# A change to a kernel

A Trainium2 kernel in raw Bass for eight cores. Each change is traced through the code before it is run; then its result is given, and at the end why.

## The inputs

From the reference program:

~~~python
D_MODEL = 1024
BATCH = 8
SEQ = 4096
DEPTH = 1
EPS = 1e-6
D_FF = 2816
CONV_CH = D_MODEL
CONV_WIDTH = 31
HEAD_DIM = 64
N_Q_HEADS = 16
N_KV_HEADS = 4
GROUP = N_Q_HEADS // N_KV_HEADS
WINDOW = 128
BLOCK = WINDOW
N_BUCKETS = 32
MAX_DISTANCE = 128
Q_W = N_Q_HEADS * HEAD_DIM
KV_W = N_KV_HEADS * HEAD_DIM
SPLITS = (2 * CONV_CH, Q_W, KV_W, KV_W, D_MODEL, D_MODEL)
IN_W = sum(SPLITS)
kernel_name = "hybrid_conformer_conv_swa_sink_macaron"
def setup_inputs(seed: int = 0) -> dict:
    key = jax.random.key(seed)
    ks = jax.random.split(key, 24)
    f32 = jnp.float32
    def w(k, shape, fan_in):
        return jax.random.normal(k, shape, f32) * (fan_in ** -0.5)
    def gain(k, n):
        return jnp.ones((n,), f32) + 0.01 * jax.random.normal(k, (n,), f32)
    return {
        "x": jax.random.normal(ks[0], (BATCH, SEQ, D_MODEL), f32),
        "ffn1_norm": gain(ks[1], D_MODEL),
        "ffn1_w_in": w(ks[2], (D_MODEL, 2 * D_FF), D_MODEL),
        "ffn1_w_out": w(ks[3], (D_FF, D_MODEL), D_FF),
        "mix_norm": gain(ks[4], D_MODEL),
        "w_in": w(ks[5], (D_MODEL, IN_W), D_MODEL),
        "conv_dw_kernel": w(ks[6], (CONV_WIDTH, CONV_CH), CONV_WIDTH),
        "conv_dw_bias": 0.01 * jax.random.normal(ks[7], (CONV_CH,), f32),
        "conv_ln_g": gain(ks[8], CONV_CH),
        "conv_ln_b": 0.01 * jax.random.normal(ks[9], (CONV_CH,), f32),
        "conv_w_proj": w(ks[10], (CONV_CH, D_MODEL), CONV_CH),
        "q_norm": gain(ks[11], HEAD_DIM),
        "k_norm": gain(ks[12], HEAD_DIM),
        "attn_sinks": jax.random.normal(ks[13], (N_Q_HEADS,), f32),
        "rel_bias": 0.1 * jax.random.normal(ks[14], (N_BUCKETS, N_Q_HEADS), f32),
        "attn_w_o": w(ks[15], (Q_W, D_MODEL), Q_W),
        "w_out": w(ks[16], (D_MODEL, D_MODEL), D_MODEL),
        "ffn2_norm": gain(ks[17], D_MODEL),
        "ffn2_w_in": w(ks[18], (D_MODEL, 2 * D_FF), D_MODEL),
        "ffn2_w_out": w(ks[19], (D_FF, D_MODEL), D_FF),
    }
~~~

## The kernel

This version passes the check below. Parts that the changes do not touch are left out, as marked.

~~~python
import math
from contextlib import ExitStack
import numpy as np
import concourse.bass as bass
import concourse.mybir as mybir
from concourse.bass_utils import run_bass_kernel_spmd
F32 = mybir.dt.float32
BF16 = mybir.dt.bfloat16
AF = mybir.ActivationFunctionType
ALU = mybir.AluOpType
S = 4096
D = 1024
DFF = 2816
FC = DFF // 128
KC = D // 128
EPS = 1e-6
CW = 31
T = 512
NT = S // T
QS = [(0, 6), (6, 12), (12, 17), (17, 22)]
NSLOT = 11
KB = 1024
FIRST = """p00 p01 t00 p02 t01 p03 t02 p10 t03 u00 p11 p12 u01 p13 t10 t11 t12 t13 u10 u11 u02 p20 u12 p21 t20 u03 p22 u13 t21 p23 u04 t22 u14
           t23 u20 p30 u05 t30 u21 p31 p32 u15 t31 u22 t32 p33 u23 u24 t33 u25 u30 u31 u32 u33 u34 u35"""
def ffn_steps(k):
    steps = []
    pend = None
    for s in range(2):
        for q, (f0, f1) in enumerate(QS):
            if k == 0 and s == 0 and q == 0:
                for w in FIRST.split():
                    i, n = int(w[1]), int(w[2])
                    steps.append(({"p": "pre", "t": "turn", "u": "up"}[w[0]], 0, 0, i, n))
                steps += [("down", 0, 0, i, 0) for i in range(4)]
                continue
            for i in range(4):
                steps += [("up", s, q, i, f) for f in range(f0, f1)]
                if pend is not None:
                    steps.append(pend)
                pend = ("down", s, q, i, 0)
    steps.append(pend)
    return steps
def norms_after(s, q, i):
    jobs = []
    if q == 3:
        jobs.append(("fin", s, i))
        if s == 0 and i > 0:
            jobs.append(("mk", 1, i - 1))
    if (s, q, i) == (1, 0, 0):
        jobs.append(("mk", 1, 3))
    return jobs
def conv_steps():
    def mix(one, other):
        out = []
        for n in range(max(len(one), len(other))):
            out += one[n:n + 1] + other[n:n + 1]
        return out
    def four(what, s, c):
        return [(what, s, c, i) for i in range(4)]
    seq = four("glu", 0, 0) + four("gate", 0, 0)
    for c in range(1, 8):
        seq += four("glu", 0, c) + mix(four("gate", 0, c), four("conv", 0, c - 1))
    seq += mix(four("glu", 1, 0), four("conv", 0, 7))
    seq += mix(four("gate", 1, 0), [("ln", 0, 0, 2), ("ln", 0, 2, 4)])
    seq += mix(four("glu", 1, 1), [("ln", 0, 4, 5), ("ln", 0, 5, 6)])
    seq += mix(four("gate", 1, 1), [("ln", 0, 6, 8), ("ln", 0, 8, 10)])
    seq += mix(four("glu", 1, 2), [("ln", 0, 10, 11), ("ln", 0, 11, 12)])
    seq += mix(four("gate", 1, 2), [("ln", 0, 12, 14), ("ln", 0, 14, 16)])
    convs = [("conv", 1, c, G) for c in range(8) for G in range(4)]
    ahead = [1, 1, 1, 2, 1, 2, 1, 2, 1, 2, 1, 2, 1, 1, 2, 1, 1, 2, 1, 1]
    for n in range(20):
        seq.append(("glu", 1, 3 + n // 4, n % 4))
        for _ in range(ahead[n]):
            seq.append(convs.pop(0))
    seq += mix(four("gate", 1, 3), convs)
    for k in range(4):
        seq += mix(four("gate", 1, 4 + k), [("ln", 1, 4 * k, 4 * k + 2), ("ln", 1, 4 * k + 2, 4 * k + 4)])
    return seq
def att_steps():
    fill = [
# ... lines 81 to 88 left out
    ]
    steps = [("q", 0, 8), ("q", 0, 0), ("b", 0, 8), ("q", 0, 1), ("b", 0, 0), ("v", 0, 0), ("v", 0, 1), ("b", 0, 1), ("q", 0, 2),
             ("q", 0, 3), ("b", 0, 2), ("q", 0, 9), ("b", 0, 3), ("q", 0, 4), ("b", 0, 9), ("q", 0, 5), ("b", 0, 4), ("q", 0, 6),
             ("b", 0, 5), ("q", 0, 7), ("b", 0, 6), ("v", 0, 2), ("b", 0, 7), ("v", 0, 3)]
    last = None
    for t in range(NT):
        for k in range(8):
            steps.append(("sc", t, k))
            for part in range(2):
                for w in fill[k][part].split():
                    if w[0] in "qbv" and t + 1 < NT:
                        steps.append((w[0], t + 1, int(w[1:])))
                    back = t - 2 if w[0] == "o" and k == 0 else t - 1
                    if w[0] in "mo" and back >= 0:
                        steps.append((w[0], back, 2 * int(w[1]) + int(w[2])))
                if part == 0 and last is not None:
                    steps.append(("av",) + last)
            last = (t, k)
    steps.append(("av",) + last)
    steps += [("o", NT - 2, x) for x in range(4, 8)]
    tail_m = [("m", NT - 1, x) for x in range(16)]
    tail_o = [("o", NT - 1, x) for x in range(8)]
    return steps, tail_m, tail_o
def build():
    nc = bass.Bass("TRN2", target_bir_lowering=False, dynamic_dma_scratch_size=8192)
    es = ExitStack()
    def din(name, shape, dtype=F32):
        return nc.dram_tensor(name, shape, dtype, kind="ExternalInput").ap()
    def scr(name, shape, dtype):
        return nc.dram_tensor(name, shape, dtype).ap()
    x_d = din("x", [S, D])
    wu_d = [din("w1u", [FC, 128, 2048])]
    wd_d = [din("w1d", [FC, 128, D])]
    wu_d.append(din("w2u", [FC, 128, 2048]))
    wd_d.append(din("w2d", [FC, 128, D]))
    wb_d = din("wb", [16, 128, 2048])
    wq_d = din("wq", [6, 128, 2048])
# ... lines 126 to 139 left out
    out_d = nc.dram_tensor("out", [S, D], F32, kind="ExternalOutput").ap()
# ... lines 141 to 148 left out
    def buf(name, kb, shape, dtype):
        off = base + int(kb * KB)
        n = int(np.prod(shape)) * (4 if dtype == F32 else 2)
        assert off % 64 == 0 and off + n <= nc.sbuf_usable_end, (name, off + n)
        return nc.alloc_sbuf_tensor_at(name, [128] + list(shape), dtype, offset=off)
    gA = buf("gA", 0, [D], F32)
    gB = buf("gB", 4, [D], F32)
    xb = [buf("x%d" % i, 8 + 4 * i, [D], F32) for i in range(16)]
    hA = [buf("hA%d" % i, 72 + 8 * i, [KC, T], BF16) for i in range(4)]
    hid = [buf("hid%d" % i, [104, 110, 198][i], [6, T], BF16) for i in range(3)]
# ... lines 159 to 161 left out
    ident = buf("ident", 170, [128], BF16)
    xnA = [buf("xnA%d" % i, 182 + 2 * i, [D], BF16) for i in range(4)]
    xnH = [buf("xnH%d" % i, 206 + 2 * i, [D], BF16) for i in range(4)]
    tfA = [[buf("tfA%d_%d" % (k, i), o, [T], F32) for i, o in enumerate(offs)]
           for k, offs in enumerate(([190, 192, 194, 196], [194, 196, 204, 206]))]
    junkA = buf("junkA", 204, [D], BF16)
    hs = [hA, [hA[3], hA[1], hA[0], hA[2]]]
    hidr = [hid, [hid[2], hid[1], hid[0]]]
# ... lines 170 to 183 left out
    EB = [buf("EB%d" % i, 194 + 6 * i, [3, T], F32) for i in range(2)]
# ... lines 185 to 189 left out
    wQ = [buf("wQ%d" % i, [116, 120, 124, 128, 144, 148][i], [KC, 256], BF16) for i in range(6)]
    sq = [buf("sq%d" % i, 160 + i, [T], BF16) for i in range(3)]
    rs = [buf("rs%d" % i, 163 + 2 * i, [T], F32) for i in range(3)]
    et = [buf("et%d" % i, 169 + 3 * i, [3, T], BF16) for i in range(2)]
# ... lines 194 to 215 left out
    ps = es.enter_context(nc.psum_tensor("ps", [128, 8, 512], F32))
    def sem(name):
        return es.enter_context(nc.semaphore("s_" + name))
    def sems(name, n):
        return [sem("%s%d" % (name, i)) for i in range(n)]
    tp_done, upa_done, upb_done, dn_done = sem("tp"), sem("upa"), sem("upb"), sem("dn")
    glug_done, glua_done, gate_done, conv_done = sem("glug"), sem("glua"), sem("gate"), sem("conv")
# ... lines 223 to 225 left out
    expd, qsq, rln, rsq, dln, den = [sem(n) for n in ("expd", "qsq", "rln", "rsq", "dln", "den")]
    hdve, mul, res, rsd, xnd = sem("hdve"), sem("mul"), sem("res"), sem("rsd"), sem("xnd")
    glud, cevd, std, agd, rvd, n1d, lnd, cst = [sem(n) for n in ("glud", "cevd", "std", "agd", "rvd", "n1d", "lnd", "cst")]
    qnd, vbd, mrg, dadd, od, ores = [sem(n) for n in ("qnd", "vbd", "mrg", "dadd", "od", "ores")]
    toepd, ptd, mgd, pcst, epd, vpd = [sem(n) for n in ("toepd", "ptd", "mgd", "pcst", "epd", "vpd")]
    x_dma, wu_dma, wd_dma = sems("x", 16), sems("wu", NSLOT), sems("wd", NSLOT)
    xo_dma, xt_dma = sems("xo", 4), sems("xt", 4)
    hB_dma, wG_dma, wS_dma, kk_dma = sems("hB", 5), sems("wG", 4), sems("wS", 3), sems("kk", 2)
    zo_dma, zi_dma, sig_dma, so_dma = sems("zo", 2), sems("zi", 4), sems("sig", 6), sems("so", 7)
    hM_dma, wQ_dma, wM_dma, wO_dma = sems("hM", 2), sem("wQ"), sem("wM"), sem("wO")
    cact_dma, sg_dma, xM_dma, xo3_dma = sems("cact", 2), sems("sgl", 6), sems("xM", 5), sems("xo3", 2)
    eb_dma = sem("eb")
    cast_dma, gain_dma, const_dma, ln_dma = [sem(n) for n in ("cast", "gain", "const", "ln")]
    F = [ffn_steps(0), ffn_steps(1)]
    UP, DN = {}, {}
    for k in range(2):
        for what, s, q, i, f in F[k]:
            if what == "up":
                UP[k, s, i, f] = len(UP) + 1
            elif what == "down":
                DN[k, s, q, i] = 8 * (len(DN) + 1)
    HIDPREV = {}
    for k in range(2):
        order = [(s, q, i) for s in range(2) for q in range(4) for i in range(4)]
        ring = [-1 if k == 0 and u == 0 else (u - 1 if k == 0 and u < 4 else (u - 4 if k == 0 else u) % 3) for u in range(32)]
        for u, key in enumerate(order):
            old = [v for v in range(u) if ring[v] == ring[u]]
            HIDPREV[(k,) + key] = (ring[u], DN[(k,) + order[old[-1]]] if old else 0)
    NRM = {}
    for i in range(4):
        for tb in range(4):
            NRM["st", 0, i, tb] = len(NRM) + 1
    for what, s, q, i, f in F[0]:
        if what == "down":
            for tag, s1, i1 in norms_after(s, q, i):
                for tb in range(4):
                    NRM[tag, s1, i1, tb] = len(NRM) + 1
    CONV = conv_steps()
    ACTN, TFFREE, SIG = {}, [], {}
    last_of = [None] * 6
    for what, s, c, i in CONV:
        for j in range({"glu": 1, "gate": 2}.get(what, 0)):
            n = len(TFFREE)
            TFFREE.append(last_of[n % 6])
            g = (8 * s + c) * 4 + i
            if what == "glu":
                ACTN["glu", g] = n
                last_of[n % 6] = (glud, g + 1)
            else:
                ACTN["gate", 2 * g + j] = n
                SIG[n % 6] = SIG.get(n % 6, 0) + 16
                SIG["tile", 4 * s + i, 2 * c + j] = (n % 6, SIG[n % 6])
                last_of[n % 6] = (sig_dma[n % 6], SIG[n % 6])
    ATT, TAIL_M, TAIL_O = att_steps()
    MIX = ATT + F[1][:2] + TAIL_M + F[1][2:4] + TAIL_O + F[1][4:]
    RUN = {"sc": 0.5, "av": 1.0, "q": 1.75, "b": 0.3, "v": 0.9, "m": 1.75, "o": 1.75}
    STAY = {"sc": 2.8, "av": 4.5, "q": 7.0, "b": 1.2, "v": 1.5, "m": 1.5, "o": 1.5}
    NUM, BK, cnt, now, until = {}, {}, {}, 0.0, [0.0] * 8
    for st in MIX:
        if st[0] in ("up", "down"):
            continue
        cnt[st[0]] = cnt.get(st[0], 0) + 1
        NUM[st] = cnt[st[0]]
        if st[0] in "mo" and st[1] == NT - 1:
            BK[st] = [4 + (cnt["m"] + cnt.get("o", 0)) % 4]
            continue
        BK[st] = sorted(range(8), key=lambda b: until[b])[:{"sc": 4, "av": 2}.get(st[0], 1)]
        now = max([now] + [until[b] for b in BK[st]]) + RUN[st[0]]
# ... lines 294 to 297 left out
    for t in range(NT):
        for tb in range(4):
            NRM["op", t, tb] = len(NRM) + 1
    XM, used = {}, [0] * 5
    for t in range(NT):
        for tb in range(4):
# ... lines 304 to 306 left out
    def wait_all(e, some, value):
        for s_ in some:
            e.wait_ge(s_, value)
    def conv_out(e):
        for sl in range(7):
            e.wait_ge(so_dma[sl], 16 * ((6 if sl == 0 else 5 if sl < 3 else 0) + (3 if sl < 2 else 2)))
    def tensor(e):
        held = {}
        def room(b):
            if b in held:
                e.wait_ge(*held[b])
        def mm8(out, lhs, rhs, n=KC):
            for j in range(n):
                inst = e.matmul(out, lhs(j), rhs(j), start=j == 0, stop=j == n - 1)
            return inst
        def turn(i, tb):
            m = 4 * i + tb
            for q in range(2):
                b = 4 + 2 * q + tb % 2
                room(b)
                e.wait_ge(xnd, m + 1)
                for k in range(4):
                    inst = e.matmul(ps[:, b, 128 * k:128 * k + 128], xnA[m % 4][:, 512 * q + 128 * k:512 * q + 128 * k + 128], ident[:],
                                    start=True, stop=True)
                inst.then_inc(tp_done, 1)
                held[b] = ((hact, hdve)[q], m + 1)
        def ffn(k, steps):
            for what, s, q, i, f in steps:
                f0, f1 = QS[q]
                if what == "turn":
                    turn(i, f)
                elif what == "up":
                    n, sl, h = UP[k, s, i, f], slots[k][f % NSLOT], hs[k][i]
                    if f == 0 and k == 1:
                        e.wait_ge(xt_dma[i], 64 + 16 * (s + 1))
                    elif f == 0 and s == 0:
                        e.wait_ge(hact, 4 * i + 4)
                        e.wait_ge(hdve, 4 * i + 4)
                    elif f == 0:
                        wait_all(e, xt_dma, 16 * (i + 1))
                    if i == 0:
                        e.wait_ge(wu_dma[sl], 16 * (4 * k + 2 * s + f // NSLOT + 1))
                    for b, c0, done, free in (((n - 1) % 2, 0, upa_done, silu), (2 + (n - 1) % 2, 128, upb_done, mul)):
                        room(b)
                        mm8(ps[:, b, :], lambda kc: wup[sl][:, kc, c0:c0 + 128], lambda kc: h[:, kc, :]).then_inc(done, 1)
                        held[b] = (free, n)
                elif what == "down":
                    r = HIDPREV[k, s, q, i][0]
                    hd = hidX if r < 0 else hidr[k][r]
                    e.wait_ge(mul, UP[k, s, i, f1 - 1])
                    if i == 0:
                        for f in range(f0, f1):
                            e.wait_ge(wd_dma[slots[k][f % NSLOT]], 16 * (4 * k + 2 * s + f // NSLOT + 1))
                    for tb in range(4):
                        for hf in range(2):
                            n = DN[k, s, q, i] - 7 + 2 * tb + hf
                            b = 4 + (n - 1) % 4
                            room(b)
                            mm8(ps[:, b, :], lambda j: hd[:, j, 128 * tb:128 * tb + 128],
                                lambda j: wdn[slots[k][(f0 + j) % NSLOT]][:, 512 * hf:512 * hf + 512], f1 - f0).then_inc(dn_done, 1)
                            held[b] = (res, n)
        e.wait_ge(cast_dma, 16)
        ffn(0, F[0])
        for what, s, c, i in CONV:
# ... lines 371 to 410 left out
        for st in MIX:
            what, t, u = st[:3]
            if what in ("up", "down"):
                ffn(1, [st])
                continue
            n, bk = NUM[st], BK[st]
            for b in bk:
# ... lines 418 to 426 left out
            elif what == "b":
                e.wait_ge(qsq, n)
                e.matmul(ps[:, bk[0], :], bones[:], sq[(n - 1) % 3][:], start=True, stop=True).then_inc(b_done, 1)
                held[bk[0]] = (rln, n)
            elif what == "v":
# ... lines 432 to 454 left out
            elif what == "av":
# ... lines 456 to 460 left out
                def lhs(w, i, k, rr):
                    return ones[rr, :] if w else vb[rr, k, 64 * (2 * p + i):64 * (2 * p + i) + 64]
                for w in range(2):
                    for hf in range(lo, 2):
                        for i in range(2):
                            e.matmul(ps[64 * i:64 * i + 64, bk[hf], 256 * w:256 * w + 256], lhs(w, i, keys[hf], slice(None)),
                                     p_[:, i, 256 * hf:256 * hf + 256], start=w == 0, stop=w == 1 and hf not in rows)
                for w in range(2):
                    for i in range(2):
# ... lines 470 to 495 left out
    def scalar(e):
        def square(x, junk, n):
            if n > 16:
                e.wait_ge(xnd, n - 16)
            if n > 1:
                e.wait_ge(sqd, n - 1)
            e.activation(out=junk, in_=x, func=AF.Square, scale=1.0 / 32, accum_out=ssum[:, (n - 1) % 16:(n - 1) % 16 + 1]).then_inc(sqd, 1)
        def turn(i, tb):
            e.wait_ge(tp_done, 2 * (4 * i + tb) + 1)
            e.activation(out=hs[0][i][:, 0:4, 128 * tb:128 * tb + 128], in_=ps[:, 4 + tb % 2, :].rearrange("p (k t) -> p k t", k=4),
                         func=AF.Copy).then_inc(hact, 1)
        def ffn(k, steps):
            for what, s, q, i, f in steps:
                if what == "pre":
                    e.wait_ge(x_dma[4 * i + f], 16)
                    square(xb[4 * i + f][:], junkA[:], 4 * i + f + 1)
                elif what == "turn":
                    turn(i, f)
                elif what == "up":
                    n = UP[k, s, i, f]
                    e.wait_ge(upa_done, n)
                    if k == 1 and n == UP[1, 0, 0, 0]:
                        e.wait_ge(ptd, 3 * 64)
                    if n > 4:
                        e.wait_ge(mul, n - 4)
                    e.activation(out=tfA[k][(n - 1) % 4][:], in_=ps[:, (n - 1) % 2, :], func=AF.Silu).then_inc(silu, 1)
                elif what == "down" and k == 0:
                    for tag, s1, i1 in norms_after(s, q, i):
                        for tb in range(4):
                            b = 4 * i1 + tb
                            if tag == "fin":
                                e.wait_ge(res, DN[k, s, q, i] - 6 + 2 * tb)
                            else:
                                e.wait_ge(x_dma[b], 48)
                            square(xb[b][:], junkA[:], NRM[tag, s1, i1, tb])
        ffn(0, F[0])
        wait_all(e, xo_dma, 16 * 8)
        for what, s, c, i in CONV:
            g = 8 * s + c
            if what == "glu":
                n = ACTN["glu", 4 * g + i]
                e.wait_ge(glug_done, 4 * g + i + 1)
                if TFFREE[n]:
                    e.wait_ge(*TFFREE[n])
                e.activation(out=tfB[n % 6][:], in_=ps[:, n % 3, :], func=AF.Tanh, scale=0.5).then_inc(tanh, 1)
            elif what == "gate":
                for j in range(2):
                    n = ACTN["gate", 2 * (4 * g + i) + j]
                    e.wait_ge(gate_done, 2 * (4 * g + i) + j + 1)
                    if TFFREE[n]:
                        e.wait_ge(*TFFREE[n])
                    e.activation(out=tfB[n % 6][:], in_=ps[:, n % 3, :], func=AF.Tanh, scale=0.5).then_inc(tanh, 1)
                if (g, i) == (7, 3):
                    e.wait_ge(eb_dma, 32)
                    for j in range(2):
                        for k in range(3):
                            e.activation(out=EB[j][:, k, :], in_=EB[j][:, k, :], func=AF.Exp).then_inc(ebx, 1)
                    e.wait_ge(const_dma, 48)
                    e.activation(out=snk[:], in_=snk[:], func=AF.Exp).then_inc(ebx, 1)
            elif what == "ln":
# ... lines 556 to 563 left out
        for idx, st in enumerate(MIX):
# ... lines 565 to 572 left out
            elif late[0] == "o" and late[2] % 2:
# ... lines 574 to 576 left out
                if m > 1:
                    e.wait_ge(xo3_dma[m % 2], 16 * (m // 2))
                square(xM[XM[t, tb][0]][:], xnM[m % 2][:], NRM["op", t, tb])
            what, t, u = st[:3]
            if what in ("up", "down"):
                ffn(1, [st])
            elif what == "q":
                n = NUM[st]
                e.wait_ge(q_done, n)
                if n > 3:
                    e.wait_ge(b_done, n - 3)
                e.activation(out=sq[(n - 1) % 3][:], in_=ps[:, BK[st][0], :], func=AF.Square).then_inc(qsq, 1)
            elif what == "b":
                n = NUM[st]
# ... lines 591 to 601 left out
                e_ = et[(n - 1) % 2]
                e.wait_ge(sc_done, n)
                if n == 1:
                    conv_out(e)
                if n > 2:
                    e.wait_ge(ptd, 3 * (n - 2))
                for i in range(2):
                    e.activation(out=e_[:, i, 256 * lo:T], in_=ps[:, bk[i], 256 * lo:T], func=AF.Exp).then_inc(expd, 1)
                for i in range(2):
                    e.activation(out=e_[mp, 2, 256 * i:256 * i + 256], in_=ps[mp, bk[2 + i], 0:256], func=AF.Exp).then_inc(expd, 1)
    def vector(e):
        def normed(x, gain, out, n):
            e.wait_ge(rsd, n)
            c = slice((n - 1) % 16, (n - 1) % 16 + 1)
            e.scalar_tensor_tensor(out=out, in0=x, scalar=rstd[:, c], in1=gain, op0=ALU.mult, op1=ALU.mult).then_inc(xnd, 1)
        def turn(i, tb):
            e.wait_ge(tp_done, 2 * (4 * i + tb) + 2)
            e.tensor_copy(out=hs[0][i][:, 4:8, 128 * tb:128 * tb + 128],
                          in_=ps[:, 6 + tb % 2, :].rearrange("p (k t) -> p k t", k=4)).then_inc(hdve, 1)
        def ffn(k, steps):
            for what, s, q, i, f in steps:
                f0, f1 = QS[q]
                if what == "pre":
                    m = 4 * i + f
                    if m > 3:
                        e.wait_ge(tp_done, 2 * (m - 3))
                    normed(xb[m][:], gA[:], xnA[m % 4][:], m + 1)
                elif what == "turn":
                    turn(i, f)
                elif what == "up":
                    n = UP[k, s, i, f]
                    r, freed = HIDPREV[k, s, q, i]
                    hd = hidX if r < 0 else hidr[k][r]
                    e.wait_ge(upb_done, n)
                    e.wait_ge(silu, n)
                    if f == f0 and freed:
                        e.wait_ge(dn_done, freed)
                    e.tensor_tensor(out=hd[:, f - f0, :], in0=ps[:, 2 + (n - 1) % 2, :], in1=tfA[k][(n - 1) % 4][:], op=ALU.mult).then_inc(mul, 1)
                elif what == "down":
                    jobs = norms_after(s, q, i) if k == 0 else []
                    fin = jobs and jobs[0][0] == "fin"
                    def store_norm(tb):
                        n, m = NRM["fin", s, i, tb], 16 * s + 4 * i + tb
                        if m > 3:
                            e.wait_ge(xo_dma[m % 4], 16 * (m // 4))
                        if m == 0:
                            e.wait_ge(const_dma, 48)
                        normed(xb[4 * i + tb][:], gB[:], xnA[m % 4][:], n)
                    for tb in range(4):
                        xt = xb[4 * i + tb]
                        if q == 0:
                            e.wait_ge(x_dma[4 * i + tb], 16 + 32 * s + 64 * k)
                        for hf in range(2):
                            n = DN[k, s, q, i] - 7 + 2 * tb + hf
                            e.wait_ge(dn_done, n)
                            if q:
                                e.wait_ge(res, DN[k, s, q - 1, i] - 7 + 2 * tb + hf)
                            xv = xt[:, 512 * hf:512 * hf + 512]
                            e.scalar_tensor_tensor(out=xv, in0=ps[:, 4 + (n - 1) % 4, :], scalar=0.5, in1=xv, op0=ALU.mult, op1=ALU.add).then_inc(res, 1)
                        if fin and tb:
                            store_norm(tb - 1)
                    if fin:
                        e.wait_ge(res, DN[k, s, q, i])
                        store_norm(3)
                    for tag, s1, i1 in jobs:
                        if tag == "mk":
                            for tb in range(4):
                                m = 4 * i1 + tb
                                if m > 3:
                                    e.wait_ge(xt_dma[m % 4], 16 * (m // 4))
                                normed(xb[m][:], gA[:], xnH[m % 4][:], NRM["mk", s1, i1, tb])
        e.wait_ge(gain_dma, 16)
        ffn(0, F[0][:F[0].index(("up", 0, 1, 2, 6))])
        e.wait_ge(pcst, 3)
        e.memset(bones[0:64, 0:64], 1.0).then_inc(cst, 1)
        e.memset(bones[64:128, 64:128], 1.0).then_inc(cst, 1)
        e.wait_ge(const_dma, 48)
        e.tensor_scalar_mul(out=qkg[:, 1:2], in0=qkg[:, 1:2], scalar1=8.0).then_inc(cst, 1)
        ffn(0, F[0][F[0].index(("up", 0, 1, 2, 6)):])
        def stats(s, r, j):
            e.wait_ge(cevd, 32 * s + 16 + 16 * j)
            if j == 0 and s == 1:
                e.wait_ge(agd, r + 1)
            e.bn_stats(out=bst[r][:, 6 * j:6 * j + 6], in_=y[:, r, 512 * j:512 * j + 512]).then_inc(std, 1)
        n_ln = 0
        for what, s, c, i in CONV:
            g = 8 * s + c
            if what == "glu":
                zf, n = zfm[c % 2], ACTN["glu", 4 * g + i]
                if g > 1 and i == 0:
                    e.wait_ge(zo_dma[c % 2], 16 * (g // 2))
                e.wait_ge(tanh, n + 1)
# ... lines 694 to 696 left out
            elif what == "conv":
                n, ch = 4 * g + i, 128 * c + 32 * i
                if n == 0:
                    wait_all(e, x_dma, 64)
                    e.wait_ge(ln_dma, 48)
                    e.tensor_scalar_mul(out=cbias[:], in0=cbias[:], scalar1=2.0).then_inc(cst, 1)
# ... lines 703 to 732 left out
        for idx, st in enumerate(MIX):
# ... lines 734 to 750 left out
            late = MIX[idx - 6] if idx > 5 else ("",)
            if late[0] != "o" or late[1] == NT - 1:
                late = MIX[idx - 3] if idx > 2 and MIX[idx - 3][1] == NT - 1 else ("",)
            if late[0] == "o" and late[2] % 2:
                t, tb = late[1], late[2] // 2
                n = NRM["op", t, tb]
                if (t, tb) == (0, 0):
                    e.wait_ge(gain_dma, 32)
                normed(xM[XM[t, tb][0]][:], gC[:], xnM[(4 * t + tb) % 2][:], n)
            what, t, u = st[:3]
            if what in ("up", "down"):
                ffn(1, [st])
            elif what == "v":
# ... lines 764 to 783 left out
                if hf == 0:
                    e.wait_ge(xM_dma[kx], 16 * (2 * use + 1))
                xv = xM[kx][:, 512 * hf:512 * hf + 512]
                e.scalar_tensor_tensor(out=xv, in0=ps[:, BK[st][0], :], scalar=0.5, in1=xv, op0=ALU.mult, op1=ALU.add).then_inc(ores, 1)
    def gpsimd(e):
        def load_up(k, s, f):
            sl = slots[k][f % NSLOT]
            e.dma_start(out=wup[sl][:], in_=wu_d[k][f].rearrange("p (k n) -> p k n", n=256)).then_inc(wu_dma[sl], 16)
        def load_dn(k, s, f):
            sl = slots[k][f % NSLOT]
            e.dma_start(out=wdn[sl][:], in_=wd_d[k][f]).then_inc(wd_dma[sl], 16)
        def rsqrt(n):
            e.wait_ge(sqd, n)
            c = slice((n - 1) % 16, (n - 1) % 16 + 1)
            e.tensor_scalar(out=ssum[:, c], in0=ssum[:, c], scalar1=EPS, scalar2=None, op0=ALU.add).then_inc(epd, 1)
            e.wait_ge(epd, n)
            e.tensor_tensor(out=rstd[:, c], in0=ssum[:, c], in1=mh[:, 0:1], op=ALU.pow).then_inc(rsd, 1)
        def after(s, f):
            return (s, f + NSLOT) if f < NSLOT else (s + 1, f - NSLOT)
        def ffn(k, steps):
            for what, s, q, i, f in steps:
                f0, f1 = QS[q]
                if what == "up" and i == 3 and after(s, f)[0] < 2 and (s, q) != (0, 3):
                    e.wait_ge(upb_done, UP[k, s, i, f])
                    load_up(k, *after(s, f))
                elif what == "down":
                    if i == 3 and after(s, f0)[0] < 2 and (s, q) != (0, 3):
                        e.wait_ge(dn_done, DN[k, s, q, i])
                        for f in range(f0, f1):
                            if after(s, f)[0] < 2:
                                load_dn(k, *after(s, f))
                    for tag, s1, i1 in norms_after(s, q, i) if k == 0 else []:
                        for tb in range(4):
                            rsqrt(NRM[tag, s1, i1, tb])
                    if (s, q, i) == (1, 0, 0):
                        wait_all(e, xt_dma, 64 if k == 0 else 96)
                        for f in range(QS[3][0], QS[3][1]):
                            load_up(k, 1, f - NSLOT)
                            load_dn(k, 1, f - NSLOT)
        e.dma_start(out=ident[:], in_=eye_d).then_inc(cast_dma, 16)
        e.memset(mh[:], -0.5).then_inc(pcst, 1)
        e.wait_ge(pcst, 1)
        rsqrt(1)
        load_up(0, 0, 0)
        rsqrt(2)
        rsqrt(3)
        load_up(0, 0, 1)
        for n in range(4, 7):
            rsqrt(n)
        for f in range(2, 6):
            load_up(0, 0, f)
        for n in range(7, 17):
            rsqrt(n)
        for f in range(6):
            load_dn(0, 0, f)
        e.memset(ones[:], 1.0).then_inc(pcst, 1)
        e.memset(bones[:], 0.0).then_inc(pcst, 1)
        e.wait_ge(upb_done, UP[0, 0, 3, 5])
        for f in range(6, 10):
            load_up(0, 0, f)
            load_dn(0, 0, f)
        e.wait_ge(dn_done, DN[0, 0, 0, 0])
        load_up(0, 0, 10)
        load_dn(0, 0, 10)
        for f in range(11, 17):
            load_up(0, 0, f)
        e.dma_start(out=cmask[:], in_=cmask_d).then_inc(cast_dma, 16)
        e.wait_ge(dn_done, DN[0, 0, 0, 3])
        for f in range(11, 17):
            load_dn(0, 0, f)
        rest = F[0].index(("up", 0, 1, 0, 6))
        cut = F[0].index(("down", 1, 2, 3, 0)) + 1
        ffn(0, F[0][rest:cut])
        def load_pair(dst, src, done):
            e.dma_start(out=dst, in_=src.rearrange("p (k n) -> p k n", n=256)).then_inc(done, 16)
        e.wait_ge(dn_done, DN[0, 1, 2, 3])
        for k in range(2):
            load_pair(wG[k][:], wb_d[k], wG_dma[k])
            load_pair(wS[k][:], wb_d[8 + k], wS_dma[k])
        ffn(0, F[0][cut:])
        e.wait_ge(dn_done, DN[0, 1, 3, 3])
        e.dma_start(out=kk[0][:], in_=kk_d[0]).then_inc(kk_dma[0], 16)
        for b in zsh:
# ... lines 867 to 869 left out
        for what, s, c, i in CONV:
# ... lines 871 to 918 left out
        for idx, st in enumerate(MIX[:len(ATT) + 4 + 16 + 8 + 2]):
            late = MIX[idx - 1] if idx else ("",)
            if late[0] == "m" and late[2] % 2:
                t, fc = late[1], late[2] // 2
                X = 16 * t + 2 * fc
# ... lines 924 to 964 left out
    def sync(e):
        def row(dst, src, done):
            e.dma_start(out=dst, in_=src.partition_broadcast(128)).then_inc(done, 16)
        def load_x(src, s, i):
            for tb in range(4):
                r0, b = (4 * s + i) * T + tb * 128, 4 * i + tb
                e.dma_start(out=xb[b][:], in_=src[r0:r0 + 128, :]).then_inc(x_dma[b], 16)
                if src is x_d and (s, i, tb) == (0, 0, 0):
                    row(gA[:], g1_d, gain_dma)
        def load_turned(dst, src, t, done):
            e.dma_start_transpose(out=dst, in_=src[t * T:(t + 1) * T, :]).then_inc(done, 16)
# ... lines 976 to 982 left out
        row(gB[:], g2_d, const_dma)
        e.dma_start(out=qkg[:], in_=qkg_d).then_inc(const_dma, 16)
        e.dma_start(out=snk[:], in_=snk_d).then_inc(const_dma, 16)
        def hB_ready(t):
            wait_all(e, xo_dma, 16 * (t + 1))
        for what, s, q, i, f in F[0]:
            if what != "down":
                continue
            for tag, s1, i1 in norms_after(s, q, i):
                if tag == "fin":
                    for tb in range(4):
                        r0, b = (4 * s + i) * T + tb * 128, 4 * i + tb
                        e.wait_ge(res, DN[0, s, q, i] - 6 + 2 * tb)
                        e.dma_start(out=x1_d[r0:r0 + 128, :], in_=xb[b][:]).then_inc(x_dma[b], 16)
                        if tb:
                            e.wait_ge(xnd, NRM["fin", s, i, tb - 1])
                            m = 16 * s + 4 * i + tb - 1
                            e.dma_start(out=xn2_d[r0 - 128:r0, :], in_=xnA[m % 4][:]).then_inc(xo_dma[m % 4], 16)
                    e.wait_ge(xnd, NRM["fin", s, i, 3])
                    m = 16 * s + 4 * i + 3
                    e.dma_start(out=xn2_d[r0:r0 + 128, :], in_=xnA[m % 4][:]).then_inc(xo_dma[m % 4], 16)
                    if s == 0:
                        for tb in range(4):
                            e.wait_ge(x_dma[4 * i + tb], 32)
                            r0 = (4 + i) * T + tb * 128
                            e.dma_start(out=xb[4 * i + tb][:], in_=x_d[r0:r0 + 128, :]).then_inc(x_dma[4 * i + tb], 16)
                    elif i == 0:
                        hB_ready(1)
# ... lines 1011 to 1016 left out
                else:
                    for tb in range(4):
                        m = 4 * i1 + tb
                        e.wait_ge(xnd, NRM["mk", 1, i1, tb])
                        if tb == 0:
                            e.wait_ge(upb_done, UP[0, 0, i1, 21])
                        e.dma_start_transpose(out=hs[0][i1][:, :, 128 * tb:128 * tb + 128], in_=xnH[m % 4][:]).then_inc(xt_dma[m % 4], 16)
            if (s, q, i) == (1, 2, 0):
                wait_all(e, xt_dma, 64)
                hB_ready(0)
                load_turned(hB[0][:], xn2_d, 0, hB_dma[0])
        e.wait_ge(dn_done, DN[0, 1, 3, 3])
        row(cbias[:], cb_d, ln_dma)
        row(lnb[:], lnb_d, ln_dma)
# ... lines 1031 to 1034 left out
        todo = []
        def load_z():
            s, c = todo.pop()
            n = 8 * s + c
            zs, zr = zsh[c % 4], z_d[c].rearrange("(g c) r m -> (c r) g m", c=8)
            e.wait_ge(zo_dma[c % 2], 16 * (n // 2 + 1))
            if n > 3:
                e.wait_ge(conv_done, 4 * (n - 3))
            if s == 0:
                e.wait_ge(pcst, 7)
                e.dma_start(out=zs[:, :, 2:130], in_=zr[:, :, 0:128]).then_inc(zi_dma[c % 4], 16)
            else:
                e.dma_start(out=zs[:], in_=zr[:, :, 126:256]).then_inc(zi_dma[c % 4], 16)
        for what, s, c, i in CONV:
# ... lines 1049 to 1077 left out
        def cact_load(t):
            conv_out(e)
            load_turned(cacts[t == NT - 1][:], cact_d, t, cact_dma[t == NT - 1])
        def sg_load(X):
            t, u = X // 16, X % 16
            if X > 5:
                e.wait_ge(mgd, (X - 6) // 2 + 1)
            k_, stored = SIG["tile", t, u]
            e.wait_ge(sig_dma[k_], stored)
            e.dma_start(out=sg[X % 6][:], in_=sig_d[t, u]).then_inc(sg_dma[X % 6], 16)
        def x1_load(t, tb):
            kx, use = XM[t, tb]
            if use:
                e.wait_ge(xM_dma[kx], 32 * use)
            r0 = t * T + 128 * tb
            e.wait_ge(x_dma[(4 * t + tb) % 16], 32 if t < 4 else 64)
            e.dma_start(out=xM[kx][:], in_=x1_d[r0:r0 + 128, :]).then_inc(xM_dma[kx], 16)
        def x2_store(t, tb):
            kx, use = XM[t, tb]
            r0 = t * T + 128 * tb
            e.wait_ge(ores, 8 * t + 2 * tb + 2)
            e.dma_start(out=x2_d[r0:r0 + 128, :], in_=xM[kx][:]).then_inc(xM_dma[kx], 16)
        def xn3_store(t, tb):
            m = 4 * t + tb
            e.wait_ge(xnd, NRM["op", t, tb])
            e.dma_start(out=xn3_d[128 * m:128 * m + 128, :], in_=xnM[m % 2][:]).then_inc(xo3_dma[m % 2], 16)
        def projected(t):
            e.wait_ge(q_done, NUM["q", t, 7])
            e.wait_ge(v_done, NUM["v", t, 3])
        def h3_load(s, i):
            t = 4 * s + i
            wait_all(e, xo3_dma, 16 * 2 * (t + 1))
            load_turned(hs[1][i][:], xn3_d, t, xt_dma[i])
# ... lines 1111 to 1163 left out
        for tb in range(4):
# ... lines 1165 to 1175 left out
        for what, s, q, i, f in F[1]:
            if what != "down" or q != 3:
                continue
            for tb in range(4):
                r0, b = (4 * s + i) * T + tb * 128, 4 * i + tb
                if (s, i, tb) == (1, 3, 3):
                    for hf in range(2):
                        c = slice(512 * hf, 512 * hf + 512)
                        e.wait_ge(res, DN[1, s, q, i] - 1 + hf)
                        e.dma_start(out=out_d[r0:r0 + 128, c], in_=xb[b][:, c]).then_inc(x_dma[12 + hf], 16)
                    continue
                e.wait_ge(res, DN[1, s, q, i] - 6 + 2 * tb)
                e.dma_start(out=out_d[r0:r0 + 128, :], in_=xb[b][:]).then_inc(x_dma[b], 16)
            if s == 0:
                if i == 0:
# ... lines 1191 to 1193 left out
                for tb in range(4):
                    e.wait_ge(x_dma[4 * i + tb], 96)
                    r0 = (4 + i) * T + tb * 128
                    e.dma_start(out=xb[4 * i + tb][:], in_=x2_d[r0:r0 + 128, :]).then_inc(x_dma[4 * i + tb], 16)
        for b in range(16):
            e.wait_ge(x_dma[b], 144 if b in (12, 13) else 112 if b == 15 else 128)
    with es:
        with nc.Block() as block:
# ... lines 1202 to 1207 left out
def bucket_of(d):
    if d < 16:
        return d
    val = np.log(np.float32(d) / np.float32(16)) / np.float32(math.log(128 / 16)) * np.float32(16)
    return min(16 + int(np.float32(val)), 31)
def lay_out(inp):
    a = {k: np.asarray(v, dtype=np.float32) for k, v in inp.items() if k != "x"}
    def pairs(w1, w2):
        n = w1.shape[1] // 128
        r = lambda w: w.reshape(KC, 128, n, 128).transpose(2, 1, 0, 3)
        return np.ascontiguousarray(np.concatenate([r(w1), r(w2)], axis=3).reshape(n, 128, 2048))
# ... lines 1219 to 1257 left out
    return {
# ... lines 1259 to 1271 left out
        "qkg": np.ascontiguousarray(np.stack([np.tile(a["q_norm"], 2), np.tile(a["k_norm"], 2)], axis=1)),
# ... lines 1273 to 1275 left out
_NC_CACHE = {}
def kernel(**inputs):
    ncores = 8
    if "nc" not in _NC_CACHE:
        _NC_CACHE["nc"] = build()
    nc = _NC_CACHE["nc"]
    x = np.ascontiguousarray(np.asarray(inputs["x"], dtype=np.float32))
    shared = lay_out(inputs)
    in_maps = [dict(shared, x=x[b]) for b in range(ncores)]
    res = run_bass_kernel_spmd(nc, in_maps, core_ids=list(range(ncores)))
    return np.stack([np.asarray(r["out"], dtype=np.float32) for r in res.results], axis=0)
~~~

## The check

Each version is built for the chip and then run in the instruction-level simulator with its race detector on. The run must end, and the outputs must be finite and agree with the reference within bounds. A version can fail by a data race, a semaphore race, a deadlock, NaN or inf, wrong values, a read of memory that it has not written, or a refusal by the build. The simulator fills memory that was never written with NaN and refuses most reads of bytes that still belong to an earlier tile.

## Change 1, to the kernel above

~~~diff
--- before.py
+++ after.py
@@ -39,7 +39,26 @@
                     steps.append(pend)
                 pend = ("down", s, q, i, 0)
     steps.append(pend)
-    return steps
+    return steps if k else with_norms(steps)
+def with_norms(steps):
+    out, todo, made = [], [], []
+    def spread(n):
+        for _ in range(n):
+            if todo:
+                out.append(("sq",) + todo[0])
+            if len(made) > 1 or (made and not todo):
+                out.append(("nm",) + made.pop(0))
+            if todo:
+                made.append(todo.pop(0))
+    for st in steps:
+        out.append(st)
+        if st[0] == "up":
+            spread(2 if len(todo) > 4 else 1)
+        elif st[0] == "down":
+            todo += [(tag, s, i, tb) for tag, s, i in norms_after(*st[1:4]) for tb in range(4)]
+    while todo or made:
+        spread(1)
+    return out
 def norms_after(s, q, i):
     jobs = []
     if q == 3:
@@ -256,10 +275,8 @@
         for tb in range(4):
             NRM["st", 0, i, tb] = len(NRM) + 1
     for what, s, q, i, f in F[0]:
-        if what == "down":
-            for tag, s1, i1 in norms_after(s, q, i):
-                for tb in range(4):
-                    NRM[tag, s1, i1, tb] = len(NRM) + 1
+        if what == "sq":
+            NRM[s, q, i, f] = len(NRM) + 1
     CONV = conv_steps()
     ACTN, TFFREE, SIG = {}, [], {}
     last_of = [None] * 6
@@ -332,7 +349,7 @@
                 held[b] = ((hact, hdve)[q], m + 1)
         def ffn(k, steps):
             for what, s, q, i, f in steps:
-                f0, f1 = QS[q]
+                f0, f1 = QS[q] if what in ("up", "down") else (0, 0)
                 if what == "turn":
                     turn(i, f)
                 elif what == "up":
@@ -519,15 +536,13 @@
                     if n > 4:
                         e.wait_ge(mul, n - 4)
                     e.activation(out=tfA[k][(n - 1) % 4][:], in_=ps[:, (n - 1) % 2, :], func=AF.Silu).then_inc(silu, 1)
-                elif what == "down" and k == 0:
-                    for tag, s1, i1 in norms_after(s, q, i):
-                        for tb in range(4):
-                            b = 4 * i1 + tb
-                            if tag == "fin":
-                                e.wait_ge(res, DN[k, s, q, i] - 6 + 2 * tb)
-                            else:
-                                e.wait_ge(x_dma[b], 48)
-                            square(xb[b][:], junkA[:], NRM[tag, s1, i1, tb])
+                elif what == "sq":
+                    tag, s1, i1, tb = s, q, i, f
+                    if tag == "fin":
+                        e.wait_ge(res, DN[k, s1, 3, i1] - 6 + 2 * tb)
+                    else:
+                        e.wait_ge(x_dma[4 * i1 + tb], 48)
+                    square(xb[4 * i1 + tb][:], junkA[:], NRM[tag, s1, i1, tb])
         ffn(0, F[0])
         wait_all(e, xo_dma, 16 * 8)
         for what, s, c, i in CONV:
@@ -620,7 +635,7 @@
                           in_=ps[:, 6 + tb % 2, :].rearrange("p (k t) -> p k t", k=4)).then_inc(hdve, 1)
         def ffn(k, steps):
             for what, s, q, i, f in steps:
-                f0, f1 = QS[q]
+                f0, f1 = QS[q] if what in ("up", "down") else (0, 0)
                 if what == "pre":
                     m = 4 * i + f
                     if m > 3:
@@ -638,15 +653,6 @@
                         e.wait_ge(dn_done, freed)
                     e.tensor_tensor(out=hd[:, f - f0, :], in0=ps[:, 2 + (n - 1) % 2, :], in1=tfA[k][(n - 1) % 4][:], op=ALU.mult).then_inc(mul, 1)
                 elif what == "down":
-                    jobs = norms_after(s, q, i) if k == 0 else []
-                    fin = jobs and jobs[0][0] == "fin"
-                    def store_norm(tb):
-                        n, m = NRM["fin", s, i, tb], 16 * s + 4 * i + tb
-                        if m > 3:
-                            e.wait_ge(xo_dma[m % 4], 16 * (m // 4))
-                        if m == 0:
-                            e.wait_ge(const_dma, 48)
-                        normed(xb[4 * i + tb][:], gB[:], xnA[m % 4][:], n)
                     for tb in range(4):
                         xt = xb[4 * i + tb]
                         if q == 0:
@@ -658,18 +664,21 @@
                                 e.wait_ge(res, DN[k, s, q - 1, i] - 7 + 2 * tb + hf)
                             xv = xt[:, 512 * hf:512 * hf + 512]
                             e.scalar_tensor_tensor(out=xv, in0=ps[:, 4 + (n - 1) % 4, :], scalar=0.5, in1=xv, op0=ALU.mult, op1=ALU.add).then_inc(res, 1)
-                        if fin and tb:
-                            store_norm(tb - 1)
-                    if fin:
-                        e.wait_ge(res, DN[k, s, q, i])
-                        store_norm(3)
-                    for tag, s1, i1 in jobs:
-                        if tag == "mk":
-                            for tb in range(4):
-                                m = 4 * i1 + tb
-                                if m > 3:
-                                    e.wait_ge(xt_dma[m % 4], 16 * (m // 4))
-                                normed(xb[m][:], gA[:], xnH[m % 4][:], NRM["mk", s1, i1, tb])
+                elif what == "nm" and s == "fin":
+                    tag, s1, i1, tb = s, q, i, f
+                    m = 16 * s1 + 4 * i1 + tb
+                    if m > 3:
+                        e.wait_ge(xo_dma[m % 4], 16 * (m // 4))
+                    if m == 0:
+                        e.wait_ge(const_dma, 48)
+                    e.wait_ge(res, DN[k, s1, 3, i1] - 6 + 2 * tb)
+                    normed(xb[4 * i1 + tb][:], gB[:], xnA[m % 4][:], NRM[tag, s1, i1, tb])
+                elif what == "nm":
+                    tag, s1, i1, tb = s, q, i, f
+                    m = 4 * i1 + tb
+                    if m > 3:
+                        e.wait_ge(xt_dma[m % 4], 16 * (m // 4))
+                    normed(xb[m][:], gA[:], xnH[m % 4][:], NRM[tag, s1, i1, tb])
         e.wait_ge(gain_dma, 16)
         ffn(0, F[0][:F[0].index(("up", 0, 1, 2, 6))])
         e.wait_ge(pcst, 3)
@@ -802,7 +811,10 @@
             return (s, f + NSLOT) if f < NSLOT else (s + 1, f - NSLOT)
         def ffn(k, steps):
             for what, s, q, i, f in steps:
-                f0, f1 = QS[q]
+                if what == "sq":
+                    rsqrt(NRM[s, q, i, f])
+                    continue
+                f0, f1 = QS[q] if what == "down" else (0, 0)
                 if what == "up" and i == 3 and after(s, f)[0] < 2 and (s, q) != (0, 3):
                     e.wait_ge(upb_done, UP[k, s, i, f])
                     load_up(k, *after(s, f))
@@ -812,9 +824,6 @@
                         for f in range(f0, f1):
                             if after(s, f)[0] < 2:
                                 load_dn(k, *after(s, f))
-                    for tag, s1, i1 in norms_after(s, q, i) if k == 0 else []:
-                        for tb in range(4):
-                            rsqrt(NRM[tag, s1, i1, tb])
                     if (s, q, i) == (1, 0, 0):
                         wait_all(e, xt_dma, 64 if k == 0 else 96)
                         for f in range(QS[3][0], QS[3][1]):
~~~

### Trace

1. The hunks, in order.
 - `ffn_steps` returns `with_norms(steps)` for k = 0. This adds five-element steps `("sq", tag, s, i, tb)` and `("nm", tag, s, i, tb)` after "up" steps.
 - `NRM` is numbered from the "sq" steps instead of from `norms_after` at each "down".
 - Tensor: `f0, f1` is guarded for the new step kinds.
 - Scalar: the squares move from "down" to "sq" (buffers `xb`, `junkA`, `ssum`; semaphores `res`, `x_dma`, `sqd`).
 - Vector: `f0, f1` is guarded. The block with `store_norm` and the "mk" loop leaves "down", and its work becomes "nm" steps (`xnA`, `xnH`, `xo_dma`, `xt_dma`, `xnd`).
 - GpSimd: `rsqrt` moves from "down" to "sq" (`ssum`, `rstd`, `epd`, `rsd`).
 - Sync and the rest of tensor are unchanged.

2. Do all readers of `F[0]` accept the new tuples? Every loop unpacks five names, and both new kinds have five. The `UP`/`DN` loop tests `what`. Tensor falls through on sq/nm. Scalar falls through on nm. GpSimd reaches neither the "up" nor the "down" branch for nm, and "up" does not need `f0, f1`. `F[0].index(("up", 0, 1, 2, 6))`, `("up", 0, 1, 0, 6)` and `("down", 1, 2, 3, 0)` still exist. Slicing and indexing are sound.

3. Is every `NRM` key made? `while todo or made: spread(1)` drains the rest, and `todo` receives the same (tag, s, i, tb) keys as before, in the same order. Numbering starts at 17 after the 16 "st" entries, so sync's keys and the counts of `sqd`, `epd` and `rsd` keep their order. An "nm" pops `made` first in, first out, so `xnd` is also counted in `NRM` order.

4. Which waits went with the removed vector block? `store_norm` had `xo_dma`, `const_dma` for m == 0, and `e.wait_ge(res, DN[k, s, q, i])` before its last call. The new "fin" branch has `xo_dma`, `const_dma` and `res` at `DN[k, s1, 3, i1] - 6 + 2 * tb`. `DN` is the eighth count of the block, so tb = 3 waits for `DN` itself and tb = 0 for the second add. Both halves of each tile are covered. The "mk" branch keeps `xt_dma`, and its `rsd` wait follows a square that waited `x_dma[b]` at 48.

5. Can a reload of `xb` overtake a postponed norm? For s = 0, sync waits `xnd` at `NRM["fin", s, i, 3]`, then `x_dma` at 32 for the store of x1, and only then loads the second half. The "nm" behind that count reads `xb`, and its square precedes it through `sqd`, `rsqrt` and `rsd`. That closes the race.

6. Where do the postponed steps land? From `pend`, the steps around the half's end run: up(0,3,1), down(0,3,0), up(0,3,2), down(0,3,1), up(0,3,3), down(0,3,2), up(1,0,0), down(0,3,3), and so on. Each up(0,3,·) block has 22 − 17 = 5 ups. Call the fin(0,0) jobs a0..a3, the fin(0,1) jobs b0..b3, and the mk(1,0) jobs m0..m3.
 - down(0,3,0) puts a0..a3 in `todo` (4, so one spread per up).
 - up(0,3,2): sq a0; sq a1; sq a2 and nm a0; sq a3 and nm a1; nm a2. This leaves made = [a3] and todo empty.
 - down(0,3,1) adds b0..b3 and m0..m3, so len(todo) = 8.

7. The five ups of (0,3,3):
 - f = 17, todo 8, two spreads: sq b0; sq b1, nm a3. todo 6.
 - f = 18, todo 6, two spreads: sq b2, nm b0; sq b3, nm b1. todo 4.
 - f = 19, todo 4, one spread: sq m0, nm b2. todo 3.
 - f = 20: sq m1, nm b3. todo 2.
 - f = 21: sq m2, nm m0. todo 1, made = [m1, m2].
 Seven of the eight squares fit, so m3 has no sq yet, and m1, m2 and m3 have no nm. down(0,3,2) only appends to `todo`; it calls no spread. Next comes up(1,0,0,0), and only after it: sq m3, nm m1, sq c0, nm m2. nm m3 follows up(1,0,0,1).

8. What does up(1,0,0,0) need? On tensor with k = 0, s = 1, i = 0, f = 0, the first branch needs k == 1 and the second needs s == 0. So the third runs: `elif f == 0: wait_all(e, xt_dma, 16 * (i + 1))`, all four `xt_dma` at 16. In the printed lines of this phase they rise only in sync's "mk" loop, where `m % 4` with i1 = 0 gives m = 0..3, one transpose per semaphore, each after `e.wait_ge(xnd, NRM["mk", 1, i1, tb])`. Lines 976 to 982 and 1011 to 1016 of sync are left out. The counts elsewhere (`wait_all(e, xt_dma, 64 ...)` after four mk blocks, and `64 + 16 * (s + 1)` for k = 1) leave no room for a further increment.

9. Who can supply those four transposes? Vector issues nm m1, m2 and m3 only after its step up(1,0,0,0), whose `e.wait_ge(upb_done, n)` needs the matmul of that very up on tensor. Scalar issues sq m3 after its own up(1,0,0,0), which holds at `e.wait_ge(upa_done, n)`. Tensor holds before that matmul, on `xt_dma[1..3]`. Engine streams wait in program order; the Trainium skill describes each engine as having its own instruction stream, synchronised with the others only through semaphores. The ring is tensor → sync's transposes → vector's norms → vector's up → tensor.

10. Did the earlier text have this ring? There the "mk" block was run whole at down(0,3,1), before up(0,3,3), on both scalar and vector. The ring comes from the spreading itself.

11. Could something else fail before this point? The `xnA` ring: nm of m > 3 waits `xo_dma[m % 4]` at 16·(m // 4), and sync stores in the same order. The `rstd` columns: `square` waits `xnd` at n − 16 before reusing a column, and `rsqrt` follows `sqd`. `junkA` is written only under `sqd` at n − 1. No new operand is introduced: the moved instructions are the same ones, on the same engines and memories. Nothing earlier than the ring turns up.

12. Weighing. The ring rests on a fixed step order and closes on every schedule: at the second half's first up, tensor, vector and scalar stop, with `xt_dma[1]`, `[2]` and `[3]` still at 0. No race or build refusal was found ahead of it. The forecast is a deadlock.

Verdict before the run: it deadlocks (chance of passing: 3 in 100).

### Result

The version deadlocked.

~~~text
DeadlockException: Deadlock detected!
simulate(): machine quiescent with 5 timeline(s) still parked — deadlock:
  Core 0: PE waits for SP, SP waits for DVE, DVE waits for PE.
  Core 0: PE is stuck at I-2861 (EventSemaphore, just after kernel.py:337): s_xt1 (Sem195) is 0 and must be >= 16. SP I-28756 (DmaTransposeAnt, kernel.py:1032) would add 16, but comes 1 instruction after I-28755, where SP is stuck; 5 more instructions would add to it.
  Core 0: SP is stuck at I-28755 (EventSemaphore, just before kernel.py:1032): s_xnd (Sem131) is 25 and must be >= 26. DVE I-23098 (TensorScalarPtr, kernel.py:631) would add 1, but comes 5 instructions after I-23093, where DVE is stuck; 70 more instructions would add to it.
  Core 0: DVE is stuck at I-23093 (EventSemaphore, just before kernel.py:654): s_upb (Sem102) is 88 and must be >= 89. PE I-2882 (Matmult, kernel.py:337) would add 1, but comes 21 instructions after I-2861, where PE is stuck; 263 more instructions would add to it.
  Core 0: PL is stuck at I-27296 (EventSemaphore, just before kernel.py:807): s_sqd (Sem117) is 27 and must be >= 28. ACT I-19313 (Activation, kernel.py:519) would add 1, but comes 6 instructions after I-19307, where ACT is stuck; 68 more instructions would add to it.
  Core 0: ACT is stuck at I-19307 (EventSemaphore, just before kernel.py:538): s_upa (Sem101) is 88 and must be >= 89. PE I-2873 (Matmult, kernel.py:337) would add 1, but comes 12 instructions after I-2861, where PE is stuck; 263 more instructions would add to it.
~~~

## Trying a fix

Steps 7 to 9 found it: PE needs s_xt1 at 16, SP s_xnd at 26, DVE s_upb at 89. Required "mk" norms must precede their half-1 up. GpSimd's `xt_dma` wait at down(1,0,0) likewise precedes its own mk(1,3) `rsqrt` calls; it must follow them.

~~~diff
--- before.py
+++ after.py
@@ -52,4 +52,7 @@
                 made.append(todo.pop(0))
     for st in steps:
+        if st[:3] == ("up", 1, 0) and st[4] == 0:
+            while ("mk", 1, st[3], 3) in todo + made:
+                spread(1)
         out.append(st)
         if st[0] == "up":
@@ -814,5 +817,4 @@
                 if what == "sq":
                     rsqrt(NRM[s, q, i, f])
-                    continue
                 f0, f1 = QS[q] if what == "down" else (0, 0)
                 if what == "up" and i == 3 and after(s, f)[0] < 2 and (s, q) != (0, 3):
@@ -825,9 +827,9 @@
                             if after(s, f)[0] < 2:
                                 load_dn(k, *after(s, f))
-                    if (s, q, i) == (1, 0, 0):
-                        wait_all(e, xt_dma, 64 if k == 0 else 96)
-                        for f in range(QS[3][0], QS[3][1]):
-                            load_up(k, 1, f - NSLOT)
-                            load_dn(k, 1, f - NSLOT)
+                if (what, s, q, i, f) == (("sq", "mk", 1, 3, 3), ("down", 1, 0, 0, 0))[k]:
+                    wait_all(e, xt_dma, 64 if k == 0 else 96)
+                    for f in range(QS[3][0], QS[3][1]):
+                        load_up(k, 1, f - NSLOT)
+                        load_dn(k, 1, f - NSLOT)
         e.dma_start(out=ident[:], in_=eye_d).then_inc(cast_dma, 16)
         e.memset(mh[:], -0.5).then_inc(pcst, 1)
~~~

The drain places three spreads before up(1,0,0,0), two before up(1,0,1,0) and two before up(1,0,2,0); mk(1,3) ends inside up(1,0,2). GpSimd issues the slot 6 to 10 loads after its last mk `rsqrt`, well before up(1,1,0,6) needs them. Each mk norm also precedes the adds of down(1,0,i) into `xb`. The counts hold; the remaining risk is a buffer overlap in left-out lines that relied on the old order of norms. Chance of passing: 88 in 100.

The patched version passed the check.

The check confirms that the patch, as a whole, cures the deadlock; it was not run on a chip. Neither the drain nor the moved GpSimd block was run alone, so the second ring is reasoned, not shown. The patch gives up some of the spreading: three, two and two spreads stand back to back before the first three blocks of half 1. The overlap that the forecast feared in left-out lines was a guess, and none showed.

## Why change 1 failed

Each engine reaches its waits in program order, so nothing that a wait needs, directly or through other engines, may stand behind that wait or behind a step that depends on it. Change 1 put the square of m3 and the norms of m1, m2 and m3 behind up(1,0,0,0) on scalar and vector, while tensor needs their transposes before that up's matmuls. Before change 1 all of mk(1,0) ran at down(0,3,1), ahead of up(1,0,0,0), and Pool ran its `rsqrt` loop before the `xt_dma` wait of down(1,0,0). A chip would hang too, since the waits are the program's own.

The trace in hindsight. Steps 6 to 9 decided it and hold: seven spreads, m3 unsquared, and the ring through sync and vector, all of which the message bears out. One fault was missed: step 8 cites `wait_all(e, xt_dma, 64 ...)` only as a count and does not ask whether Pool reaches it before the mk(1,3) `rsqrt`. In the failing version it does, so a second ring stood behind the first. The patched version makes that wait follow the last of those `rsqrt` calls. The left-out sync lines of step 8 did not matter: the message puts SP just before the printed transpose. The result settles the main ring; the Pool one was never run by itself.

To carry over. When work is spread over later steps, count the slots before the first consumer that waits for it on every engine, and check each wait left in place for a producer, or anything the producer itself needs, that has moved behind it.
